# A change to a kernel

A Trainium2 kernel in raw Bass. Each change is traced through the code before it is run; then its result is given, and at the end why.

## The inputs

From the reference program:

~~~python
D_MODEL = 1024
BATCH = 1
SEQ = 256
DEPTH = 1
RET_HEADS = 4
RET_QK_DIM = 128
RET_V_DIM = 256
RET_CHUNK = 128
ROPE_BASE = 10000.0
MOBA_HEADS = 8
MOBA_HEAD_DIM = 128
MOBA_BLOCK = 256
MOBA_TOPK = 3
MOBA_Q_CHUNK = 16
D_FF = 2816
CONV_WIDTH = 3
NORM_EPS = 1e-6
RET_QK = RET_HEADS * RET_QK_DIM
RET_V = RET_HEADS * RET_V_DIM
MOBA_W = MOBA_HEADS * MOBA_HEAD_DIM
IN_SPLITS = (RET_QK, RET_QK, RET_V, RET_V, MOBA_W, MOBA_W, MOBA_W)
D_IN = RET_QK * 2 + RET_V * 2 + MOBA_W * 3
kernel_name = "hybrid_retention_moba_convffn"
_drawn_inputs = setup_inputs
def setup_inputs(seed: int = 0) -> dict:
    key = jax.random.key(seed)
    ks = jax.random.split(key, 18)
    f32 = jnp.float32
    def nrm(k, shape, fan_in):
        return jax.random.normal(k, shape, f32) * (fan_in ** -0.5)
    def gain(k, shape):
        return 1.0 + 0.02 * jax.random.normal(k, shape, f32)
    def small(k, shape):
        return 0.02 * jax.random.normal(k, shape, f32)
    L = DEPTH
    return {
        "x": jax.random.normal(ks[0], (BATCH, SEQ, D_MODEL), f32),
        "attn_norm": gain(ks[1], (L, D_MODEL)),
        "w_in": nrm(ks[2], (L, D_MODEL, D_IN), D_MODEL),
        "ret_norm_gain": gain(ks[3], (L, RET_V)),
        "ret_norm_bias": small(ks[4], (L, RET_V)),
        "moba_q_gain": gain(ks[5], (L, MOBA_HEAD_DIM)),
        "moba_k_gain": gain(ks[6], (L, MOBA_HEAD_DIM)),
        "w_ret_o": nrm(ks[7], (L, RET_V, D_MODEL), RET_V),
        "w_moba_o": nrm(ks[8], (L, MOBA_W, D_MODEL), MOBA_W),
        "w_gate": nrm(ks[9], (L, D_MODEL, 2 * D_MODEL), D_MODEL),
        "b_gate": small(ks[10], (L, 2 * D_MODEL)),
        "w_out": nrm(ks[11], (L, D_MODEL, D_MODEL), D_MODEL),
        "ffn_norm": gain(ks[12], (L, D_MODEL)),
        "w_up": nrm(ks[13], (L, D_MODEL, 2 * D_FF), D_MODEL),
        "conv_w": nrm(ks[14], (L, CONV_WIDTH, 2 * D_FF), CONV_WIDTH),
        "conv_b": small(ks[15], (L, 2 * D_FF)),
        "w_down": nrm(ks[16], (L, D_FF, D_MODEL), D_FF),
    }
def setup_inputs(seed=0):
    import zlib
    import numpy as np
    out = dict(_drawn_inputs(seed))
    spreads = {}
    factors = {'attn_norm': 3.532,
     'ret_norm_gain': 8.0,
     'ret_norm_bias': 8.0,
     'moba_q_gain': 8.0,
     'moba_k_gain': 8.0,
     'b_gate': 8.0,
     'ffn_norm': 12.365,
     'conv_b': 12.013}
    for name, (base, spread) in spreads.items():
        noise = np.random.default_rng([zlib.crc32(name.encode()), seed]).standard_normal(out[name].shape)
        drawn = base * np.exp(spread * noise) if base else spread * noise
        out[name] = __import__('jax').numpy.asarray(drawn.astype(out[name].dtype))
    for name, factor in factors.items():
        out[name] = (out[name] * factor).astype(out[name].dtype)
    return out
~~~

## The kernel

This version passes the check below. Parts that the changes do not touch are left out, as marked.

~~~python
import math
import numpy as np
import concourse.bass as bass
from concourse import mybir
from contextlib import ExitStack
P = 128
SEQ, D = 256, 1024
NT = SEQ // P
KT = D // P
RET_HEADS, RET_QK, RET_V = 4, 128, 256
MOBA_HEADS, HEAD = 8, 128
D_FF = 2816
EPS = 1e-6
BLOCK_COLS = 512
HALF_ELEMS = 2048
SLOTS = 4
SHIFT = 8
UP_COLS = 256
UP_BLOCKS = D_FF // UP_COLS
DOWN_HALVES = D_FF // P // 2
WARM_UP = 7
X_PIECES = ((0, 1), (1, 2), (2, 4), (4, 8))
QK_SCALE = 1.0 / math.sqrt(HEAD)
MASKED = -3.0e38
# ... lines 25 to 27 left out
TOKEN_BLOCKS = (V_R0, V_R1, Q_M0, Q_M1, K_M0, K_M1, V_M0, V_M1, OUT0, OUT1, UP0)
DOWN_FIRST_HALF = 2 * (UP0 + UP_BLOCKS)
OUT_PIECES = ((0, 0, 512), (0, 512, 1024), (1, 0, 512), (1, 512, 768), (1, 768, 1024))
HALVES = DOWN_FIRST_HALF + DOWN_HALVES
UNITS = {}
# ... lines 33 to 37 left out
def unit(name, j):
    return UNITS[name][0] + j
COL_Q_GAIN, COL_K_GAIN, COL_RET_GAIN, COL_RET_BIAS, COL_GATE_BIAS, COL_CONV = 0, 1, 2, 10, 18, 34
CONV_COLS = 16 * UP_BLOCKS
COLS = COL_CONV + CONV_COLS
def hybrid_layer(nc, x, x_chan0, x_chan1, x_chan2, x_chan3, weights, gain_row_in, cols, ident_in, mask_in, rotary_in, decay_in, out):
# ... lines 44 to 46 left out
    ALU = mybir.AluOpType
    ACT = mybir.ActivationFunctionType
    x_view = x.rearrange("(t p) d -> p t d", p=P)
    out_view = out.rearrange("(t p) d -> p t d", p=P)
    with ExitStack() as ctx:
        def sb(name, shape, dt=f32):
            return ctx.enter_context(nc.sbuf_tensor(name, shape, dt))
        def sem(name):
            return ctx.enter_context(nc.semaphore(name))
# ... lines 56 to 103 left out
        PAD = 2
# ... lines 105 to 109 left out
        discard = a_hi[:, 2 * KT:2 * KT + 4, :].rearrange("p k (i c) -> p (k i) c", c=P)
        prod = area[:, 6144:7168].rearrange("p (b m s) -> p b m s", b=2, m=2)
        x_tok = xs[:, :].rearrange("p (t d) -> p t d", t=NT)
        x_t = xs[:, :].rearrange("p (k s) -> p k s", k=KT)
        hn_t = area[:, 2048:4096].rearrange("p (k s) -> p k s", k=KT)
        y_tok = ys[:, :].rearrange("p (t d) -> p t d", t=NT)
        qn = xs[:, :].rearrange("p (b t d) -> p b t d", b=2, t=NT)
        ret_probs = xs[:, 0:1536].rearrange("p (h s) -> p h s", h=4)
        probs = [xs[:, 0:1536].rearrange("p (h s) -> p h s", h=4),
                 ys[:, 0:1536].rearrange("p (h s) -> p h s", h=4)]
        merged = ys[:, :].rearrange("p (k s) -> p k s", k=KT)
        planes, turned = ([part.bitcast(u16).rearrange(form, t=NT, w=2, h=4) for part in parts] for form, parts in (
            ("p (t w h c) -> p t w h c", (area[:, 4096:5120], ys[:, 0:1024])),
            ("p (t w h s) -> p t w h s", (area[:, 5120:6144], ys[:, 1024:2048]))))
        bank = [ctx.enter_context(nc.psum_tensor(f"bank{i}", [P, 512], f32)) for i in range(8)]
        raw_loaded = [sem(f"raw_loaded{r}") for r in range(SLOTS)]
        raw_start = [sem(f"raw_start{i}") for i in range(SLOTS - 1 + 3)]
        x_chan_loaded = [sem(f"x_chan_loaded{c}") for c in range(len(X_PIECES))]
        xg_hi_ready = sem("xg_hi_ready")
        xg_lo_ready = sem("xg_lo_ready")
        hn_ready = sem("hn_ready")
        warm_done = sem("warm_done")
        hi_ready = sem("hi_ready")
        lo_ready = sem("lo_ready")
        piece_hi = sem("piece_hi")
        piece_lo = sem("piece_lo")
        half_used = sem("half_used")
        bank_read = [sem(f"bank_read{s}") for s in range(2)]
        unit_made = sem("unit_made")
        unit_read = [sem(f"unit_read{k}") for k in range(4)]
        x_loaded = [sem(f"x_loaded{t}") for t in range(NT)]
        ident_loaded = sem("ident_loaded")
        rotary_loaded = sem("rotary_loaded")
        tables_loaded = sem("tables_loaded")
        x_again = sem("x_again")
        gain2_loaded = sem("gain2_loaded")
        zeros_ready = sem("zeros_ready")
        sums_x = [sem(f"sums_x{t}") for t in range(NT)]
        inv_x_ready = sem("inv_x_ready")
        h_hi_ready = sem("h_hi_ready")
        h_ready = sem("h_ready")
        rot_ready = sem("rot_ready")
        v_hi_ready = sem("v_hi_ready")
        ret_p_hi_ready = sem("ret_p_hi_ready")
        ret_p_split = sem("ret_p_split")
        gn_stats_ready = sem("gn_stats_ready")
        gn_rstd_ready = sem("gn_rstd_ready")
        sums_qk = sem("sums_qk")
        inv_qk_ready = sem("inv_qk_ready")
        ret_affine = sem("ret_affine")
        ret_gated = sem("ret_gated")
        ret_hi_ready = sem("ret_hi_ready")
        ret_split = sem("ret_split")
        neg_max_ready = sem("neg_max_ready")
        exp_done = sem("exp_done")
        probs_ready = sem("probs_ready")
        attn_hi_ready = sem("attn_hi_ready")
        merged_ready = sem("merged_ready")
        merged_hi_ready = sem("merged_hi_ready")
        merged_split = sem("merged_split")
        out_summed = sem("out_summed")
        sums_x2 = sem("sums_x2")
        inv_x2_ready = sem("inv_x2_ready")
        xn2_ready = sem("xn2_ready")
        up_summed = sem("up_summed")
        h2_hi_ready = sem("h2_hi_ready")
        pads_ready = sem("pads_ready")
        up_tok_ready = sem("up_tok_ready")
        up_in_ready = sem("up_in_ready")
        conv_gate_done = sem("conv_gate_done")
        silu_done = sem("silu_done")
        prod_ready = sem("prod_ready")
        a_hi_ready = sem("a_hi_ready")
        a_split = sem("a_split")
        piece_summed = sem("piece_summed")
        last_columns_added = sem("last_columns_added")
        out_ready = sem("out_ready")
        stored = sem("stored")
        planes_ready = sem("planes_ready")
        heads_turned = [[sem(f"heads_turned{i}{t}") for t in range(NT)] for i in range(2)]
        heads_joined = sem("heads_joined")
        gains_ready = sem("gains_ready")
        k_scaled = sem("k_scaled")
        dve_step = sem("dve_step")
        pool_step = sem("pool_step")
        def ubank(u):
            return bank[4 + u % 4]
        def wait_unit_read(eng, u):
            eng.wait_ge(unit_read[u % 4], u // 4 + 1)
        def wait_bank_read(eng, b, j):
            eng.wait_ge(bank_read[b % 2], 2 * (b // 2) + j + 1)
        def block_bank(b, j):
            return bank[2 * (b % 2) + j]
        def w_parts(n, r=None):
            r = n % SLOTS if r is None else r
            if isinstance(n, int):
                moving = n // 2 in TOKEN_BLOCKS or n >= DOWN_FIRST_HALF + 2
            else:
                moving = False
            first = SHIFT if moving else 0
            return [w_pair[r][:, first + HALF_ELEMS * i:first + HALF_ELEMS * i + HALF_ELEMS] for i in range(2)]
        block = ctx.enter_context(nc.Block())
        @block.sync
        def _(sp):
            def load_quarters(r, q0, q1, done):
                part = weights[r, 32 * q0:32 * q1, :].rearrange("g (s c) -> (g s) c", c=512 * (q1 - q0))
                sp.dma_start(raw[r][:, 512 * q0:512 * q1], part).then_inc(done, 16)
            def load_x_chan(c, piece):
                k0, k1 = X_PIECES[c]
                a, z = 2 * KT + SEQ * k0 if k0 else 0, 2 * KT + SEQ * k1
                sp.dma_start(x_head[:, a:z], piece).then_inc(x_chan_loaded[c], 16)
            load_x_chan(0, x_chan0)
            load_quarters(0, 0, 1, raw_start[0])
            load_x_chan(1, x_chan1)
            load_quarters(0, 1, 2, raw_start[1])
            load_x_chan(2, x_chan2)
            load_quarters(0, 2, 3, raw_start[2])
            load_quarters(0, 3, 4, raw_loaded[0])
            load_x_chan(3, x_chan3)
            for r in range(1, SLOTS):
                load_quarters(r, 0, 2, raw_start[r + 2])
                load_quarters(r, 2, 4, raw_loaded[r])
                if r == 2:
                    for t in range(NT):
                        sp.dma_start(y_tok[:, t, :], x_view[:, t, :]).then_inc(x_loaded[t], 16)
            sp.dma_start(ident[:, :], ident_in).then_inc(ident_loaded, 16)
            for r in range(SLOTS):
                sp.wait_ge(lo_ready, r + 1)
                sp.dma_start(raw[r][:, :], weights[SLOTS + r]).then_inc(raw_loaded[r], 16)
                if r == 0:
                    sp.dma_start(rotary, rotary_in).then_inc(rotary_loaded, 16)
                if r == SLOTS - 1:
                    sp.dma_start(decay, decay_in).then_inc(tables_loaded, 16)
                    sp.dma_start(mask[:, :], mask_in).then_inc(tables_loaded, 16)
                    sp.dma_start(col[:, :], cols).then_inc(tables_loaded, 16)
            def turn_heads(q):
                for t in range(NT):
                    sp.wait_ge(planes_ready, 2 * q + t + 1)
                    if q % 2:
                        sp.wait_ge(heads_joined, 2 * (q - 1) + t + 1)
                    for w in range(2):
                        for h in range(4):
                            sp.dma_start(turned[q // 2][:, t, w, h, :], planes[q // 2][:, t, w, h, :], transpose=True)\
                                .then_inc(heads_turned[q % 2][t], 16)
            ROUNDS = (HALVES - SLOTS) // SLOTS
            TURN_LAST = 2 * K_M1 + 9
            for n in range(2 * SLOTS, TURN_LAST + 1):
                sp.wait_ge(lo_ready, n - SLOTS + 1)
                sp.dma_start(raw[n % SLOTS][:, :], weights[n]).then_inc(raw_loaded[n % SLOTS], 16)
                if n >= 2 * Q_M0 + 9 and n % 2:
                    turn_heads((n - 9) // 2 - Q_M0)
            with sp.Fori(TURN_LAST // SLOTS, ROUNDS) as i:
                for r in range(SLOTS):
                    sp.wait_ge(lo_ready, i * SLOTS + (r + 1))
                    sp.dma_start(raw[r][:, :], weights[i * SLOTS + (r + SLOTS)]).then_inc(raw_loaded[r], 16)
            for n in range(SLOTS * (ROUNDS + 1), HALVES):
                sp.wait_ge(lo_ready, n - SLOTS + 1)
                sp.dma_start(raw[n % SLOTS][:, :], weights[n]).then_inc(raw_loaded[n % SLOTS], 16)
            for q, (t, c0, c1) in enumerate(OUT_PIECES):
                sp.wait_ge(out_ready, q + 1)
                sp.dma_start(out_view[:, t, c0:c1], y_tok[:, t, c0:c1]).then_inc(stored, 16)
            sp.wait_ge(stored, 16 * len(OUT_PIECES))
        @block.gpsimd
        def _(pool):
            done = [0]
            def step(ins):
                done[0] += 1
                ins.then_inc(pool_step, 1)
                pool.wait_ge(pool_step, done[0])
            def inv_sqrt(dst, src, factor, width):
                step(nc.gpsimd.tensor_scalar(dst, src, factor, EPS, ALU.mult, ALU.add))
                return nc.gpsimd.tensor_tensor(dst, dst, neg_half[:, 0:width], ALU.pow)
            def split_words(q):
                for t in range(NT):
                    wait_bank_read(pool, Q_M0 + q, t)
                    if q % 2:
                        pool.wait_ge(heads_turned[0][t], 16 * 8 * (q // 2 + 1))
                    elif q:
                        pool.wait_ge(unit_made, unit("ret_t1", 1) + 1)
                    nc.gpsimd.tensor_copy(planes[q // 2][:, t].rearrange("p w h c -> p w (h c)"),
                                          qn[:, q % 2, t].bitcast(u16).rearrange("p (c w) -> p w c", w=2))\
                        .then_inc(planes_ready, 1)
            nc.gpsimd.memset(w_parts(SLOTS - 1)[1][:, 0:P].bitcast(f32), 0.0).then_inc(zeros_ready, 1)
            step(nc.gpsimd.memset(neg_half[:, :], -0.5))
            for t in range(NT):
                pool.wait_ge(sums_x[t], 1)
                inv_sqrt(inv_x[:, t:t + 1], ss_x[:, t:t + 1], 1.0 / D, 1).then_inc(inv_x_ready, 1)
            pool.wait_ge(gn_stats_ready, 1)
            inv_sqrt(gn_rstd[:, :], gn_mv[:, :, 1], 1.0, 8).then_inc(gn_rstd_ready, 1)
            for q in range(4):
                pool.wait_ge(sums_qk, 2 * (q + 1))
                inv_sqrt(inv_qk[:, q, :], ss_qk[:, q, :], 1.0 / HEAD, 8).then_inc(inv_qk_ready, 1)
                split_words(q)
            nc.gpsimd.tensor_tensor(col[:, COL_K_GAIN:COL_K_GAIN + 1], col[:, COL_K_GAIN:COL_K_GAIN + 1],
                                    col[:, COL_Q_GAIN:COL_Q_GAIN + 1], ALU.mult).then_inc(gains_ready, 1)
            pool.wait_ge(unit_made, unit("probs0", 3) + 1)
            pool.dma_start(x_tok, x_view).then_inc(x_again, 16)
            pool.dma_start(gain_row, gain_row_in.partition_broadcast(P)).then_inc(gain2_loaded, 16)
            for t in range(NT):
                pool.wait_ge(sums_x2, 2 * t + 1)
                step(nc.gpsimd.tensor_scalar(inv_x2[:, t:t + 1], ss_x2[:, 2 * t:2 * t + 1], 1.0 / D, EPS,
                                             ALU.mult, ALU.add))
                pool.wait_ge(sums_x2, 2 * t + 2)
                step(nc.gpsimd.tensor_scalar(inv_x2[:, t:t + 1], ss_x2[:, 2 * t + 1:2 * t + 2], 1.0 / D,
                                             inv_x2[:, t:t + 1], ALU.mult, ALU.add))
                nc.gpsimd.tensor_tensor(inv_x2[:, t:t + 1], inv_x2[:, t:t + 1], neg_half[:, 0:1], ALU.pow)\
                    .then_inc(inv_x2_ready, 1)
        @block.tensor
        def _(pe):
            mm = nc.tensor.matmul
            def wait_bank_free(b):
                if b >= 2:
                    wait_bank_read(pe, b - 2, 1)
            def start_unit(name, j):
                u = unit(name, j)
                if u >= 4:
                    wait_unit_read(pe, u - 4)
                return ubank(u)
            def token_half(out_banks, n, tiles, first, last):
                hi, lo = (w.rearrange("p (k c) -> p k c", k=4) for w in w_parts(n))
                for kk, t in [(kk, t) for kk in range(4) for t in range(NT)]:
                    k = tiles[kk]
                    s_hi, s_lo = (part[:, k, P * t:P * t + P] for part in (h_hi, h_lo))
                    o = out_banks[t][:, :]
                    mm(o, s_hi, hi[:, kk, :], start=(first and kk == 0), stop=False)
                    mm(o, s_hi, lo[:, kk, :], start=False, stop=False)
                    ins = mm(o, s_lo, hi[:, kk, :], start=False, stop=(last and kk == 3))
                return ins
            def first_half(b, h):
                n = 2 * b + h
                out_banks = [block_bank(b, t)[:, :] for t in range(NT)]
                hi, lo = (w.rearrange("p (k c) -> p k c", k=4) for w in w_parts(n))
                for kk in range(4):
                    k = 4 * h + kk
                    pe.wait_ge(piece_hi, 4 * n + kk + 1)
                    if b == V_R0:
                        pe.wait_ge(xg_hi_ready, k + 1)
                    for t in range(NT):
                        mm(out_banks[t], xg_hi[:, k, P * t:P * t + P], hi[:, kk, :], start=(k == 0), stop=False)
                    if b == V_R0:
                        pe.wait_ge(xg_lo_ready, k + 1)
                    for t in range(NT):
                        mm(out_banks[t], xg_lo[:, k, P * t:P * t + P], hi[:, kk, :], start=False, stop=False)
                    if kk < 3:
                        pe.wait_ge(piece_lo, 3 * n + kk + 1)
                    else:
                        pe.wait_ge(lo_ready, n + 1)
                    for t in range(NT):
                        ins = mm(out_banks[t], xg_hi[:, k, P * t:P * t + P], lo[:, kk, :], start=False,
                                 stop=(k == KT - 1))
                ins.then_inc(half_used, 1)
            def token_block(b):
                for h in range(2):
                    n = 2 * b + h
                    pe.wait_ge(lo_ready, n + 1)
                    if h == 0:
                        wait_bank_free(b)
                    token_half([block_bank(b, t) for t in range(NT)], n, range(4 * h, 4 * h + 4), h == 0, h == 1)\
                        .then_inc(half_used, 1)
            def channel_half(banks, n, slot, r_hi, r_lo, h):
                hi, lo = (w.rearrange("p (k c) -> p k c", k=4) for w in w_parts(n, slot))
                for m in range(4):
                    o = banks[m // 2][:, SEQ * (m % 2):SEQ * (m % 2) + SEQ]
                    for kk in range(4):
                        k = 4 * h + kk
                        s_hi, s_lo = hi[:, kk, P * m:P * m + P], lo[:, kk, P * m:P * m + P]
                        mm(o, s_hi, r_hi[:, k, :], start=(k == 0 and m % 2 == 0), stop=False)
                        mm(o, s_hi, r_lo[:, k, :], start=False, stop=False)
                        ins = mm(o, s_lo, r_hi[:, k, :], start=False, stop=(k == KT - 1 and m % 2 == 1))
                return ins
            def channel_block(b, r_hi, r_lo, between=None):
                for h in range(2):
                    n = 2 * b + h
                    pe.wait_ge(lo_ready, n + 1)
                    if b == G_R0:
                        pe.wait_ge(h_ready, h + 1)
                    if h == 0:
                        wait_bank_free(b)
                    channel_half([block_bank(b, 0), block_bank(b, 1)], n, n % SLOTS, r_hi, r_lo, h)\
                        .then_inc(half_used, 1)
                    if h == 0 and between:
                        between()
            def transposes(name, j, pieces):
                o = start_unit(name, j)
                for c, piece in enumerate(pieces):
                    ins = nc.tensor.transpose(o[:, P * c:P * c + P], piece, ident[:, :])
                ins.then_inc(unit_made, 1)
            pe.wait_ge(zeros_ready, 1)
            zeros = w_parts(SLOTS - 1)[1][:, 0:P]
            zeros_4 = zeros.unsqueeze(1).broadcast_to([P, 4, P])
            def keep_warm(count):
                for _ in range(count):
                    ins = mm(bank[7][:, :].rearrange("p (b c) -> p b c", b=4), zeros, zeros_4, start=True, stop=True)
                return ins
            keep_warm(WARM_UP).then_inc(warm_done, 1)
            def inv_rows():
                pe.wait_ge(ident_loaded, 16)
                pe.wait_ge(inv_x_ready, NT)
                o = start_unit("inv_row", 0)
                for t in range(NT):
                    ins = mm(o[:, P * t:P * t + P], inv_x[:, t:t + 1].broadcast_to([P, P]), ident[:, :],
                             start=(t == 0), stop=(t == NT - 1))
                ins.then_inc(unit_made, 1)
            def tail_ret_scores():
                for h in range(RET_HEADS):
                    if h == 0:
                        pe.wait_ge(rot_ready, 4)
                    o = start_unit("ret_scores", h)
                    mm(o[:, 0:SEQ], kr_t[:, h, 0:P], qr_t[:, h, :], start=True, stop=False)
                    mm(o[:, SEQ:SEQ + P], kr_t[:, h, P:SEQ], qr_t[:, h, P:SEQ], start=False, stop=True)\
                        .then_inc(unit_made, 1)
            def split_product(o, stationary, moving, start, stop):
                (s_hi, s_lo), (m_hi, m_lo) = stationary, moving
                mm(o, s_hi, m_hi, start=start, stop=False)
                mm(o, s_hi, m_lo, start=False, stop=False)
                return mm(o, s_lo, m_hi, start=False, stop=stop)
            def tail_ret_out():
                wait_bank_read(pe, V_R0, 1)
                wait_bank_read(pe, V_R1, 1)
                for h in range(RET_HEADS):
                    pe.wait_ge(ret_p_split, h + 1)
                    o = start_unit("ret_out", h)
                    v0, v1 = ([part[:, t, h, :] for part in v_r] for t in range(NT))
                    p0, p1, p2 = ([part[:, h, P * c:P * c + P] for part in ret_p] for c in range(3))
                    split_product(o[:, 0:RET_V], p0, v0, True, False)
                    split_product(o[:, RET_V:2 * RET_V], p1, v0, False, False)
                    split_product(o[:, RET_V:2 * RET_V], p2, v1, False, True).then_inc(unit_made, 1)
            def tail_ret_transpose(g):
                for j in range(2):
                    i = 2 * g + j
                    wait_unit_read(pe, unit("ret_out", i))
                    transposes(f"ret_t{g}", j,
                               [y_tok[:, t, P * k:P * k + P] for k in (2 * i, 2 * i + 1) for t in range(NT)])
            def tail_scores(g):
                for j in range(4):
                    h = 4 * g + j
                    if j == 0:
                        pe.wait_ge(heads_joined, 2 * g + 2)
                        pe.wait_ge(k_scaled, NT * (g + 1))
                    o = start_unit(f"scores{g}", j)
                    mm(o[:, 0:P], qm_t[:, h, 0:P], km_t[:, h, 0:P], start=True, stop=False)
                    mm(o[:, P:P + SEQ], qm_t[:, h, P:SEQ], km_t[:, h, :], start=False, stop=True)\
                        .then_inc(unit_made, 1)
            def tail_probs(g):
                for j in range(4):
                    pe.wait_ge(probs_ready, 4 * g + j + 1)
                    transposes(f"probs{g}", j, [probs[g][:, j, P * c:P * c + P] for c in range(3)])
# ... lines 457 to 503 left out
            def one_tile(o, n, t, kh, first, last, after=None):
                hi, lo = (w.rearrange("p (k c) -> p k c", k=4) for w in w_parts(n))
                for kk in range(4):
                    k = 4 * kh + kk
                    s_hi, s_lo = (part[:, k, P * t:P * t + P] for part in (h_hi, h_lo))
                    mm(o, s_hi, hi[:, kk, :], start=(first and kk == 0), stop=False)
                    mm(o, s_hi, lo[:, kk, :], start=False, stop=False)
                    ins = mm(o, s_lo, hi[:, kk, :], start=False, stop=(last and kk == 3))
                    if after and kk == 1:
                        after()
                return ins
            def h2_transposes(t):
                for kh in range(2):
                    pe.wait_ge(xn2_ready, 2 * t + kh + 1)
                    transposes(f"h2_t{t}", kh, [y_tok[:, t, P * k:P * k + P] for k in range(4 * kh, 4 * kh + 4)])
            def up_transposes(t):
                pe.wait_ge(up_tok_ready, t + 1)
                transposes("up_chan", t, [y_tok[:, t, P * m:P * m + P] for m in range(4)])
# ... lines 522 to 549 left out
            def up_half(b, n, free, slot, jj, h):
                pe.wait_ge(lo_ready, n + 1)
                if h == 0:
                    pe.wait_ge(bank_read[jj], free)
                channel_half([bank[2 * jj], bank[2 * jj + 1]], n, slot, h_hi, h_lo, h).then_inc(half_used, 1)
# ... lines 555 to 597 left out
        def _(act):
            A = nc.scalar.activation
            nc.scalar.preload_act_table(ACT.Square)
            def split(n, r=None, count=None):
                r = n % SLOTS if r is None else r
                act.wait_ge(raw_loaded[r], 16 * (n // SLOTS + 1) if count is None else count)
                if not isinstance(n, int) or n >= SLOTS:
                    act.wait_ge(half_used, n - (SLOTS - 1))
                A(w_parts(n, r)[0], raw[r][:, :], ACT.Copy).then_inc(hi_ready, 1)
            def split_quarter(n, q):
                if q == (2 if n else 3):
                    act.wait_ge(raw_loaded[n], 16)
                elif q == 0 or n == 0:
                    act.wait_ge(raw_start[n + 2 if n else q], 16)
                c = slice(512 * q, 512 * q + 512)
                A(w_parts(n)[0][:, c], raw[n][:, c], ACT.Copy).then_inc(piece_hi, 1)
            def xg_high(k):
                A(xg_hi[:, k, :], x_t[:, k, :], ACT.Identity, scale=gain_col[:, k:k + 1]).then_inc(xg_hi_ready, 1)
# ... lines 616 to 627 left out
            def copy_block(b, dst):
                for t in range(NT):
                    act.wait_ge(half_used, 2 * b + 2)
                    A(dst(t), block_bank(b, t)[:, :], ACT.Copy).then_inc(bank_read[b % 2], 1)
            def ret_values_high(b):
                for t in range(NT):
                    act.wait_ge(half_used, 2 * b + 2)
                    act.wait_ge(inv_x_ready, t + 1)
                    h = 2 * (b - V_R0)
                    A(v_r[0][:, t, h:h + 2, :], block_bank(b, t)[:, :].rearrange("p (h d) -> p h d", h=2), ACT.Identity,
                      scale=inv_x[:, t:t + 1]).then_inc(v_hi_ready, 1)
            def ret_probs_high():
                for h in range(RET_HEADS):
                    wait_unit_read(act, unit("ret_scores", h))
                    A(ret_p[0][:, h, :], ret_probs[:, h, :], ACT.Copy).then_inc(ret_p_hi_ready, 1)
            def h_high():
                for kh in range(2):
                    k = slice(4 * kh, 4 * kh + 4)
                    if kh == 0:
                        act.wait_ge(hn_ready, 1)
                    else:
                        wait_unit_read(act, unit("inv_row", 0))
                    A(h_hi[:, k, :], hn_t[:, k, :], ACT.Copy).then_inc(h_hi_ready, 1)
            def scale_keys(g):
                act.wait_ge(gains_ready, 1)
                for t in range(NT):
                    act.wait_ge(heads_joined, 2 * (2 + g) + t + 1)
                    part = km_t[:, 4 * g:4 * g + 4, P * t:P * t + P]
                    A(part, part, ACT.Identity, scale=col[:, COL_K_GAIN:COL_K_GAIN + 1]).then_inc(k_scaled, 1)
            def silu_gates(b):
                act.wait_ge(half_used, 2 * b + 2)
                for j in range(2):
                    k = 4 * (b - G_R0) + 2 * j
                    A(g_t[:, k:k + 2, :], block_bank(b, j)[:, :].rearrange("p (m s) -> p m s", m=2), ACT.Silu)\
                        .then_inc(bank_read[b % 2], 1)
            def square_heads(b):
                act.wait_ge(half_used, 2 * b + 2)
                if b > Q_M0:
                    act.wait_ge(sums_qk, 2 * (b - Q_M0))
                for t in range(NT):
                    for h in range(4):
                        ins = A(discard[:, 4 * t + h, :], block_bank(b, t)[:, HEAD * h:HEAD * h + HEAD], ACT.Square,
                                accum_out=ss_qk[:, b - Q_M0, 4 * t + h:4 * t + h + 1])
                    ins.then_inc(sums_qk, 1)
            def sigmoid_gates(b, first, bias):
                act.wait_ge(half_used, 2 * b + 2)
                for j in range(2):
                    if first == GATE_M0:
                        wait_bank_read(act, RET_O1, 1)
                    for i in range(2):
                        k = 4 * (b - first) + 2 * j + i
                        c = COL_GATE_BIAS + bias + k
                        ins = A(gates[:, k, :], block_bank(b, j)[:, SEQ * i:SEQ * i + SEQ], ACT.Sigmoid,
                                bias=col[:, c:c + 1])
                    ins.then_inc(bank_read[b % 2], 1)
# ... lines 683 to 695 left out
            def exps(g):
                act.wait_ge(neg_max_ready, g + 1)
                for j in range(4):
                    for c, (lo_c, hi_c) in enumerate(((0, P), (P, P + SEQ))):
                        i = 8 * g + 2 * j + c
                        ins = A(probs[g][:, j, lo_c:hi_c], probs[g][:, j, lo_c:hi_c], ACT.Exp, scale=QK_SCALE,
                                bias=neg_max[:, i:i + 1], accum_out=row_sum[:, i:i + 1])
                ins.then_inc(exp_done, 1)
            def probs_read(g):
                for j in range(4):
                    u = unit(f"probs{g}", j)
                    act.wait_ge(unit_made, u + 1)
                    A(probs_t[:, 4 * g + j, :], ubank(u)[:, 0:3 * P], ACT.Copy).then_inc(unit_read[u % 4], 1)
            def attn_read(g):
                for j in range(2):
                    u = unit(f"moba_out{g}", j)
                    k = KT + 4 * g + 2 * j
                    act.wait_ge(unit_made, u + 1)
                    A(a_hi[:, k:k + 2, :], ubank(u)[:, :].rearrange("p (m s) -> p m s", m=2), ACT.Copy)\
                        .then_inc(attn_hi_ready, 1)
            def merged_high(b):
                for j in range(2):
                    i = 2 * (b - MOBA_O0) + j
                    act.wait_ge(merged_ready, i + 1)
                    A(h_hi[:, 2 * i:2 * i + 2, :], merged[:, 2 * i:2 * i + 2, :], ACT.Copy).then_inc(merged_hi_ready, 1)
            def square_x2(t, c):
                wait_bank_read(act, OUT0 + c, t)
                A(y_tok[:, t, 512 * c:512 * c + 512], x_tok[:, t, 512 * c:512 * c + 512], ACT.Square,
                  accum_out=ss_x2[:, 2 * t + c:2 * t + c + 1]).then_inc(sums_x2, 1)
            def h2_high(t):
                for kh in range(2):
                    u = unit(f"h2_t{t}", kh)
                    act.wait_ge(unit_made, u + 1)
                    A(h_hi[:, 4 * kh:4 * kh + 4, P * t:P * t + P],
                      ubank(u)[:, :].rearrange("p (k s) -> p k s", k=4), ACT.Copy).then_inc(h2_hi_ready, 1)
            def up_tok_read(t):
                if t == 0:
                    act.wait_ge(up_summed, 1)
                else:
                    act.wait_ge(half_used, 2 * UP0 + 2)
                A(y_tok[:, t, 0:512], block_bank(UP0, t)[:, :], ACT.Copy).then_inc(up_tok_ready, 1)
# ... lines 737 to 791 left out
            def up_silu(jj, read):
                act.wait_ge(conv_gate_done, read)
                A(conv[:, jj, 0:2, :], conv[:, jj, 0:2, :], ACT.Silu).then_inc(silu_done, 1)
            def up_high(jj, k, ready):
                act.wait_ge(prod_ready, ready)
                A(a_hi[:, k, :], prod[:, jj, :, :], ACT.Copy).then_inc(a_hi_ready, 1)
# ... lines 798 to 818 left out
            split(2 * UP0 + 6)
            up_high(1, slice(2, 4), 2)
            split(2 * UP0 + 7)
            with act.Fori(1, UP_BLOCKS // 2) as i:
                for jj in range(2):
                    up_read(jj, i * 4 + (2 * UP0 + 2 * jj + 2), i * 2 + (jj - 1),
                            i * 2 + (jj + 1), lambda c: col[:, bass.ds(i * 32 + (COL_CONV + 16 * jj + c), 1)])
                    r = 2 * jj
                    split(i * 4 + (2 * UP0 + 4 + r), r, i * 16 + 16 * ((2 * UP0 + 4) // SLOTS + 1))
                    up_high(jj, bass.ds(i * 4 + 2 * jj, 2), i * 2 + (jj + 1))
                    r = 2 * jj + 1
                    split(i * 4 + (2 * UP0 + 4 + r), r, i * 16 + 16 * ((2 * UP0 + 4) // SLOTS + 1))
            b = UP_BLOCKS - 1
            up_read(0, DOWN_FIRST_HALF, b - 1, b + 1,
                    lambda c: col[:, COL_CONV + 16 * b + c:COL_CONV + 16 * b + c + 1])
            up_high(0, slice(2 * b, 2 * b + 2), b + 1)
            for n in range(DOWN_FIRST_HALF + 2, HALVES):
                split(n)
        @block.vector
        def _(dve):
            tt = nc.vector.tensor_tensor
            ts = nc.vector.tensor_scalar
            stt = nc.vector.scalar_tensor_tensor
            done = [0]
            def step(ins):
                done[0] += 1
                ins.then_inc(dve_step, 1)
                dve.wait_ge(dve_step, done[0])
            def split(n, r=None):
                r = n % SLOTS if r is None else r
                dve.wait_ge(hi_ready, n - 3)
                hi, lo = w_parts(n, r)
                tt(lo, raw[r][:, :], hi.bitcast(f32), ALU.subtract).then_inc(lo_ready, 1)
            def split_quarter(n, q):
                dve.wait_ge(piece_hi, 4 * n + q + 1)
                c = slice(512 * q, 512 * q + 512)
                hi, lo = w_parts(n)
                tt(lo[:, c], raw[n][:, c], hi[:, c].bitcast(f32), ALU.subtract)\
                    .then_inc(piece_lo if q < 3 else lo_ready, 1)
            def xg_low(k):
                dve.wait_ge(xg_hi_ready, k + 1)
                stt(out=xg_lo[:, k, :], in0=x_t[:, k, :], scalar=gain_col[:, k:k + 1], in1=xg_hi[:, k, :].bitcast(f32),
                    op0=ALU.mult, op1=ALU.subtract).then_inc(xg_lo_ready, 1)
            def scale_tables():
                u = unit("inv_row", 0)
                dve.wait_ge(unit_made, u + 1)
                dve.wait_ge(rotary_loaded, 16)
                for table in (cos_t, sin_t):
                    ins = tt(table, table, ubank(u)[:, 0:SEQ], ALU.mult)
                step(ins)
            def normalise():
                u = unit("inv_row", 0)
                for k in range(KT):
                    ins = stt(out=hn_t[:, k, :], in0=x_t[:, k, :], scalar=gain_col[:, k:k + 1], in1=ubank(u)[:, 0:SEQ],
                              op0=ALU.mult, op1=ALU.mult)
                    if k == 3:
                        ins.then_inc(hn_ready, 1)
                ins.then_inc(unit_read[u % 4], 1)
            def h_low():
                for kh in range(2):
                    k = slice(4 * kh, 4 * kh + 4)
                    dve.wait_ge(h_hi_ready, kh + 1)
                    tt(h_lo[:, k, :], hn_t[:, k, :], h_hi[:, k, :].bitcast(f32), ALU.subtract).then_inc(h_ready, 1)
                dve.wait_ge(h_ready, 2)
            for c, (k0, k1) in enumerate(X_PIECES):
                dve.wait_ge(x_chan_loaded[c], 16)
                for k in range(k0, k1):
                    xg_low(k)
                    split_quarter(k // 4, k % 4)
            for n in (2, 3):
                if n == 3:
                    dve.wait_ge(warm_done, 1)
                for q in range(4):
                    split_quarter(n, q)
            def rotate(b):
                dve.wait_ge(half_used, 2 * b + 2)
                half = RET_QK // 2
                tmp = ys[:, 0:512].rearrange("p (h s) -> p h s", h=2)
                def spread(table, a, z):
                    return table[a:z, :].unsqueeze(1).broadcast_to([z - a, 2, SEQ])
                for j in range(2):
                    ps = block_bank(b, j)[:, :].rearrange("p (h s) -> p h s", h=2)
                    dst = (qr_t if b == Q_R else kr_t)[:, 2 * j:2 * j + 2, :]
                    tt(dst, ps, spread(cos_t, 0, P), ALU.mult)
                    tt(tmp[0:half], ps[half:P], spread(sin_t, half, P), ALU.mult)
                    tt(tmp[half:P], ps[0:half], spread(sin_t, 0, half), ALU.mult).then_inc(bank_read[b % 2], 1)
                    wait_bank_read(dve, b, j)
                    tt(dst, dst, tmp, ALU.add).then_inc(rot_ready, 1)
                    dve.wait_ge(rot_ready, 2 * (b - Q_R) + j + 1)
            def decays():
                dve.wait_ge(tables_loaded, 48)
                for h in range(RET_HEADS):
                    u = unit("ret_scores", h)
                    dve.wait_ge(unit_made, u + 1)
                    tt(ret_probs[:, h, :], ubank(u)[:, 0:3 * P], decay[:, 3 * P * h:3 * P * h + 3 * P], ALU.mult)\
                        .then_inc(unit_read[u % 4], 1)
            def ret_probs_low():
                for h in range(RET_HEADS):
                    dve.wait_ge(ret_p_hi_ready, h + 1)
                    tt(ret_p[1][:, h, :], ret_probs[:, h, :], ret_p[0][:, h, :].bitcast(f32), ALU.subtract)\
                        .then_inc(ret_p_split, 1)
            def ret_values_low(b):
                for t in range(NT):
                    dve.wait_ge(v_hi_ready, 2 * (b - V_R0) + t + 1)
                    h = 2 * (b - V_R0)
                    stt(out=v_r[1][:, t, h:h + 2, :], in0=block_bank(b, t)[:, :].rearrange("p (h d) -> p h d", h=2),
                        scalar=inv_x[:, t:t + 1], in1=v_r[0][:, t, h:h + 2, :].bitcast(f32),
                        op0=ALU.mult, op1=ALU.subtract).then_inc(bank_read[b % 2], 1)
            def group_stats():
                for h in range(RET_HEADS):
                    dve.wait_ge(unit_made, unit("ret_out", h) + 1)
                    for t in range(NT):
                        ins = nc.vector.bn_stats(gn_stats[:, 2 * h + t, :],
                                                 ubank(unit("ret_out", h))[:, RET_V * t:RET_V * t + RET_V])
                step(ins)
                for i in range(8):
                    ins = nc.vector.bn_aggr(gn_mv[:, i, :], gn_stats[:, i, :])
                ins.then_inc(gn_stats_ready, 1)
                dve.wait_ge(gn_stats_ready, 1)
            def group_norm():
                dve.wait_ge(gn_rstd_ready, 1)
                for h in range(RET_HEADS):
                    u = unit("ret_out", h)
                    for t in range(NT):
                        i = 2 * h + t
                        ins = ts(y_tok[:, t, RET_V * h:RET_V * h + RET_V], ubank(u)[:, RET_V * t:RET_V * t + RET_V],
                                 gn_mv[:, i, 0:1], gn_rstd[:, i:i + 1], ALU.subtract, ALU.mult)
                    ins.then_inc(unit_read[u % 4], 1)
            def qk_norm(b):
                q = b - Q_M0
                dve.wait_ge(inv_qk_ready, q + 1)
                if q >= 2:
                    dve.wait_ge(planes_ready, 2 * (q - 2) + 2)
                for t in range(NT):
                    tt(qn[:, q % 2, t].rearrange("p (h d) -> p h d", h=4),
                       block_bank(b, t)[:, :].rearrange("p (h d) -> p h d", h=4),
                       inv_qk[:, q, 4 * t:4 * t + 4].unsqueeze(2).broadcast_to([P, 4, HEAD]), ALU.mult)\
                        .then_inc(bank_read[b % 2], 1)
            def join_words(q):
                for t in range(NT):
                    dve.wait_ge(heads_turned[q % 2][t], 16 * 8 * (q // 2 + 1))
                    dst = (qm_t if q < 2 else km_t)[:, 4 * (q % 2):4 * (q % 2) + 4, P * t:P * t + P]
                    nc.vector.tensor_copy(dst.bitcast(u16).rearrange("p h (s w) -> p w h s", w=2), turned[q // 2][:, t])\
                        .then_inc(heads_joined, 1)
            def ret_gate(g):
                for j in range(2 * g, 2 * g + 2):
                    wait_unit_read(dve, unit(f"ret_t{g}", j % 2))
                    k = slice(2 * j, 2 * j + 2)
                    tt(ret_t[:, k, :], ret_t[:, k, :], g_t[:, k, :], ALU.mult).then_inc(ret_gated, 1)
            def ret_low(g):
                for j in range(2 * g, 2 * g + 2):
                    k = slice(2 * j, 2 * j + 2)
                    dve.wait_ge(ret_hi_ready, j + 1)
                    tt(a_lo[:, k, :], ret_t[:, k, :], a_hi[:, k, :].bitcast(f32), ALU.subtract).then_inc(ret_split, 1)
            def masked_max(g):
                for j in range(4):
                    u = unit(f"scores{g}", j)
                    dve.wait_ge(unit_made, u + 1)
                    for c, (lo_c, hi_c) in enumerate(((0, P), (P, P + SEQ))):
                        i = 8 * g + 2 * j + c
                        ins = nc.vector.tensor_tensor_reduce(
                            out=probs[g][:, j, lo_c:hi_c], in0=ubank(u)[:, lo_c:hi_c],
                            in1=mask[:, 2 * P - (hi_c - lo_c):2 * P], scale=1.0, scalar=MASKED,
                            op0=ALU.add, op1=ALU.max, accum_out=row_max[:, i:i + 1])
                    ins.then_inc(unit_read[u % 4], 1)
                wait_unit_read(dve, unit(f"scores{g}", 3))
                ts(neg_max[:, 8 * g:8 * g + 8], row_max[:, 8 * g:8 * g + 8], -QK_SCALE, None, ALU.mult)\
                    .then_inc(neg_max_ready, 1)
            def normalise_probs(g):
                dve.wait_ge(exp_done, g + 1)
                step(nc.vector.reciprocal(inv_sum[:, 8 * g:8 * g + 8], row_sum[:, 8 * g:8 * g + 8]))
                for j in range(4):
                    for c, (lo_c, hi_c) in enumerate(((0, P), (P, P + SEQ))):
                        i = 8 * g + 2 * j + c
                        ins = ts(probs[g][:, j, lo_c:hi_c], probs[g][:, j, lo_c:hi_c], inv_sum[:, i:i + 1], None,
                                 ALU.mult)
                    ins.then_inc(probs_ready, 1)
            def attn_low(g):
                for j in range(2):
                    u = unit(f"moba_out{g}", j)
                    k = slice(KT + 4 * g + 2 * j, KT + 4 * g + 2 * j + 2)
                    dve.wait_ge(attn_hi_ready, 2 * g + j + 1)
                    tt(a_lo[:, k, :], ubank(u)[:, :].rearrange("p (m s) -> p m s", m=2), a_hi[:, k, :].bitcast(f32),
                       ALU.subtract).then_inc(unit_read[u % 4], 1)
            def gate_ret(b):
                dve.wait_ge(half_used, 2 * b + 2)
                if b == RET_O0:
                    dve.wait_ge(unit_made, unit("probs1", 3) + 1)
                    wait_bank_read(dve, GATE_R0, 1)
                    wait_bank_read(dve, GATE_R1, 1)
                for j in range(2):
                    k = slice(4 * (b - RET_O0) + 2 * j, 4 * (b - RET_O0) + 2 * j + 2)
                    tt(merged[:, k, :], block_bank(b, j)[:, :].rearrange("p (m s) -> p m s", m=2), gates[:, k, :],
                       ALU.mult).then_inc(bank_read[b % 2], 1)
                wait_bank_read(dve, b, 1)
            def gate_moba(b):
                dve.wait_ge(half_used, 2 * b + 2)
                if b == MOBA_O0:
                    wait_bank_read(dve, GATE_M0, 1)
                    wait_bank_read(dve, GATE_M1, 1)
                for j in range(2):
                    i = 2 * (b - MOBA_O0) + j
                    k = slice(2 * i, 2 * i + 2)
                    tt(gates[:, k, :], block_bank(b, j)[:, :].rearrange("p (m s) -> p m s", m=2), gates[:, k, :],
                       ALU.mult).then_inc(bank_read[b % 2], 1)
                    wait_bank_read(dve, b, j)
                    tt(merged[:, k, :], merged[:, k, :], gates[:, k, :], ALU.add).then_inc(merged_ready, 1)
                for j in range(2):
                    i = 2 * (b - MOBA_O0) + j
                    k = slice(2 * i, 2 * i + 2)
                    dve.wait_ge(merged_hi_ready, i + 1)
                    tt(h_lo[:, k, :], merged[:, k, :], h_hi[:, k, :].bitcast(f32), ALU.subtract)\
                        .then_inc(merged_split, 1)
            def residual(t, c):
                if t == 0:
                    dve.wait_ge(out_summed, c + 1)
                else:
                    dve.wait_ge(half_used, 2 * OUT0 + 3 + c)
                if (t, c) == (0, 0):
                    dve.wait_ge(x_again, 16)
                tt(x_tok[:, t, 512 * c:512 * c + 512], block_bank(OUT0 + c, t)[:, :],
                   x_tok[:, t, 512 * c:512 * c + 512], ALU.add).then_inc(bank_read[c], 1)
            def normalise2(t):
                if t == 0:
                    dve.wait_ge(gain2_loaded, 16)
                dve.wait_ge(inv_x2_ready, t + 1)
                for c in range(2):
                    stt(out=y_tok[:, t, 512 * c:512 * c + 512], in0=x_tok[:, t, 512 * c:512 * c + 512],
                        scalar=inv_x2[:, t:t + 1], in1=gain_row[:, 512 * c:512 * c + 512],
                        op0=ALU.mult, op1=ALU.mult).then_inc(xn2_ready, 1)
            def h2_low(t):
                for kh in range(2):
                    u = unit(f"h2_t{t}", kh)
                    dve.wait_ge(h2_hi_ready, 2 * t + kh + 1)
                    part = (slice(None), slice(4 * kh, 4 * kh + 4), slice(P * t, P * t + P))
                    tt(h_lo[part], ubank(u)[:, :].rearrange("p (k s) -> p k s", k=4), h_hi[part].bitcast(f32),
                       ALU.subtract).then_inc(unit_read[u % 4], 1)
            first = {
                V_R1: lambda: ret_values_low(V_R1),
                Q_R: lambda: rotate(Q_R), K_R: lambda: rotate(K_R),
                G_R0: decays, G_R1: group_stats,
                V_M1: lambda: masked_max(0), GATE_R0: lambda: masked_max(1),
                RET_O0: lambda: attn_low(0), RET_O1: lambda: (gate_ret(RET_O1), attn_low(1)),
                MOBA_O0: lambda: gate_moba(MOBA_O0), MOBA_O1: lambda: gate_moba(MOBA_O1),
            }
            second = {
                V_R0: lambda: (ret_values_low(V_R0), scale_tables()), V_R1: lambda: (normalise(), h_low()),
                G_R0: ret_probs_low,
                G_R1: group_norm,
                Q_M0: lambda: qk_norm(Q_M0), Q_M1: lambda: (qk_norm(Q_M1), ret_gate(0), ret_low(0)),
                K_M0: lambda: (qk_norm(K_M0), ret_gate(1), ret_low(1)),
                K_M1: lambda: qk_norm(K_M1),
                V_M1: lambda: normalise_probs(0), GATE_R0: lambda: normalise_probs(1),
                RET_O0: lambda: gate_ret(RET_O0),
            }
            for b in range(OUT0):
                if b == MOBA_O1:
                    split(2 * b + 4)
                first.get(b, lambda: None)()
                if b != MOBA_O1:
                    split(2 * b + 4)
                second.get(b, lambda: None)()
                split(2 * b + 5)
                if Q_M1 <= b <= V_M0:
                    join_words(b - Q_M1)
            residual(0, 0)
            residual(0, 1)
            normalise2(0)
            split(2 * UP0)
            split(2 * UP0 + 1)
            residual(1, 0)
            h2_low(0)
            residual(1, 1)
            normalise2(1)
            h2_low(1)
            split(2 * UP0 + 2)
            split(2 * UP0 + 3)
            for jj in range(2):
                nc.vector.memset(u_in[:, jj, :, 0:PAD], 0.0).then_inc(pads_ready, 1)
            dve.wait_ge(pads_ready, 2)
            def up_conv(jj, read, silu, conv_col, conv_steps):
# ... lines 1100 to 1113 left out
            def up_low(jj, k, ready):
                dve.wait_ge(a_hi_ready, ready)
                tt(a_lo[:, k, :], prod[:, jj, :, :], a_hi[:, k, :].bitcast(f32), ALU.subtract).then_inc(a_split, 1)
# ... lines 1117 to 1152 left out
def _block_halves(w, columns):
    m = w[:, columns].reshape(2, 4, P, BLOCK_COLS).transpose(0, 2, 1, 3)
    return [m[0].reshape(P, HALF_ELEMS), m[1].reshape(P, HALF_ELEMS)]
def _columns(v):
    return v.reshape(-1, P).T
# ... lines 1158 to 1191 left out
def kernel(x, attn_norm, w_in, ret_norm_gain, ret_norm_bias, moba_q_gain, moba_k_gain, w_ret_o, w_moba_o,
# ... lines 1193 to 1214 left out
    args = [nc.dram_tensor(k, v.shape, mybir.dt.from_np(v.dtype), kind="ExternalInput").ap()
            for k, v in arrays.items()]
    out = nc.dram_tensor("out_dram", (SEQ, D), mybir.dt.float32, kind="ExternalOutput").ap()
# ... lines 1218 to 1221 left out
~~~

## The check

Each version is built for the chip and then run in the instruction-level simulator with its race detector on. The run must end, and the outputs must be finite and agree with the reference within bounds. A version can fail by a data race, a semaphore race, a deadlock, NaN or inf, wrong values, a read of memory that it has not written, or a refusal by the build. The simulator fills memory that was never written with NaN and refuses most reads of bytes that still belong to an earlier tile.

## Change 1, to the kernel above

~~~diff
--- before.py
+++ after.py
@@ -247,10 +247,7 @@
                     sp.wait_ge(planes_ready, 2 * q + t + 1)
                     if q % 2:
                         sp.wait_ge(heads_joined, 2 * (q - 1) + t + 1)
-                    for w in range(2):
-                        for h in range(4):
-                            sp.dma_start(turned[q // 2][:, t, w, h, :], planes[q // 2][:, t, w, h, :], transpose=True)\
-                                .then_inc(heads_turned[q % 2][t], 16)
+                    sp.dma_start(turned[q // 2][:, t].rearrange("p w h s -> p (w h) s"), planes[q // 2][:, t].rearrange("p w h c -> p (w h c)"), transpose=True).then_inc(heads_turned[q % 2][t], 16)
             ROUNDS = (HALVES - SLOTS) // SLOTS
             TURN_LAST = 2 * K_M1 + 9
             for n in range(2 * SLOTS, TURN_LAST + 1):
@@ -283,7 +280,7 @@
                 for t in range(NT):
                     wait_bank_read(pool, Q_M0 + q, t)
                     if q % 2:
-                        pool.wait_ge(heads_turned[0][t], 16 * 8 * (q // 2 + 1))
+                        pool.wait_ge(heads_turned[0][t], 16 * (q // 2 + 1))
                     elif q:
                         pool.wait_ge(unit_made, unit("ret_t1", 1) + 1)
                     nc.gpsimd.tensor_copy(planes[q // 2][:, t].rearrange("p w h c -> p w (h c)"),
@@ -956,7 +953,7 @@
                         .then_inc(bank_read[b % 2], 1)
             def join_words(q):
                 for t in range(NT):
-                    dve.wait_ge(heads_turned[q % 2][t], 16 * 8 * (q // 2 + 1))
+                    dve.wait_ge(heads_turned[q % 2][t], 16 * (q // 2 + 1))
                     dst = (qm_t if q < 2 else km_t)[:, 4 * (q % 2):4 * (q % 2) + 4, P * t:P * t + P]
                     nc.vector.tensor_copy(dst.bitcast(u16).rearrange("p h (s w) -> p w h s", w=2), turned[q // 2][:, t])\
                         .then_inc(heads_joined, 1)
~~~

### Trace

1. Hunks in order.
 - `turn_heads`: eight DMA transposes per (q, t), each [128,128] u16, become one. Its destination is `turned[q // 2][:, t]` viewed as [128, 8, 128]; its source is `planes[q // 2][:, t]` viewed as [128, 1024]. The increment is one +16 on `heads_turned[q % 2][t]`.
 - `split_words`: the wait on `heads_turned[0][t]` drops from `16 * 8 * (q // 2 + 1)` to `16 * (q // 2 + 1)`.
 - `join_words`: the same drop on `heads_turned[q % 2][t]`.

2. Shapes of the new operands. `planes[0]` is `area[:, 4096:5120]`, 1024 fp32 columns, so 2048 u16 as (t w h c) = 2·2·4·128. Fixing t leaves 1024 adjacent u16, so `"p w h c -> p (w h c)"` merges dims whose strides are 512, 128 and 1. `turned[0]` is `area[:, 5120:6144]` with the same layout, and `p (w h) s` merges strides 512 and 128 into eight steps of 128. Partition stays in dim 0 on both sides. For q = 2 and 3 the buffers are `ys[:, 0:1024]` and `ys[:, 1024:2048]`. Source and destination are disjoint in each case, and t = 1 starts 2048 bytes after t = 0.

3. Are these legal for a transposing DMA? The Trainium skill's DMA page asks for issue from SP or ACT, an SBUF destination, a 2-byte dtype, a partition count that is a multiple of 16, and 32-byte alignment. The queue is SP, the dtype u16, and there are 128 partitions. Block offsets are multiples of 256 bytes within regions starting at multiples of 4096 bytes inside their tensors. No cast or accumulate is present. Element counts agree: 128·1024 in, 128·8·128 out.

4. Does each element land where the eight calls put it? Before, `turned[c, w, h, s] = planes[s, w, h, c]`. The transpose of [128, 1024] has 1024 rows r = 512w + 128h + c, each of 128 values s. With eight 128-row blocks laid in the middle dim, r = 128n + c goes to partition c, block n = 4w + h, which is the old result. If the rows were instead dealt as r = 8c + n, the heads would be scrambled. The skill does not say how a 3-D destination is filled; it describes tile-wise transposition, and 128-row blocks are the reading that fits a destination of 128 partitions with 128 contiguous values per block. This remains the one point that printed lines do not settle.

5. Counts. `turn_heads` runs for odd n from `2 * Q_M0 + 9` to `2 * K_M1 + 9`, giving q = 0, 1, 2, 3. `heads_turned[0][t]` gets 16 at q = 0 and 32 at q = 2; `heads_turned[1][t]` gets 16 at q = 1 and 32 at q = 3. `join_words(0)` and `(1)` wait for 16, `(2)` and `(3)` for 32. Pool waits for 16 at q = 1 and 32 at q = 3. Every threshold is reached, and each needs the whole DMA.

6. Could two in-flight DMAs fill one threshold? The q = 2 transposes need `planes_ready` 5 and 6. Pool issues those after its q = 1 wait on `heads_turned[0][t] >= 16`, and after `wait_bank_read` of K_M0, which DVE supplies in `qk_norm(K_M0)`. DVE ran `join_words(0)` in iteration Q_M1, earlier. For index 1, q = 3 needs `qk_norm(K_M1)`, after `join_words(1)` at the end of iteration K_M0. So each semaphore holds one DMA in flight at a time.

7. Is `planes` overwritten while it is being read? At q = 1, Pool writes `planes[0][:, t]` only after `heads_turned[0][t]` reaches 16, the full completion of the only reader of that half. At q = 3 the threshold is 32. For q = 2 the buffer changes to `ys`, guarded by the untouched `ret_t1` wait.

8. Is `turned` overwritten before it is joined? At q = 1, SP still waits for `heads_joined >= t + 1`, and at q = 3 for `4 + t + 1`. The join of q reads all of `turned[q // 2][:, t]`, now written by a single DMA whose full count it awaits.

9. Progress and stream exclusivity. The position of `turn_heads` among the weight loads is unaltered, and its remaining waits keep their values. The removed loop held no waits. All transposes still issue from SP, so the skill's warning about two transposing streams does not arise. Descriptor count falls well short of 65,535 per engine on any tile-wise split.

10. Forecast: ordering and counts close on every q and t. The riskiest access is the merged destination `turned[...]` as [128, 8, 128]. Its bytes are exactly the old ones, and its consumer is held by `heads_turned ... 16 * (q // 2 + 1)`. The residue is how the merged transpose is accepted and filled; a refusal or permuted heads would come from there. A pass is the likelier end.

Verdict before the run: it passes the check (chance of passing: 75 in 100).

### Result

The version passed the check.

## Why change 1 passed

A near version was refused by the build:

~~~text
AssertionError: DMA transpose output [[16384, 128], [1, 512]] ([step, size] per dimension) must address, in order, exactly what the instruction writes: on each of 128 partitions, 4 run(s) of 128 consecutive elements, one per 128 source columns. Each run starts 0 elements after the one before: the output's middle step rounded toward 0 to a multiple of 16, or 0 with no middle dimension or one of size 1. A contiguous [128, 4, 128] output always matches.
  line 1216, in kernel: hybrid_layer(nc, *args, out)
  line 212, in hybrid_layer: @block.sync
  line 258, in _: turn_heads((n - 9) // 2 - Q_M0)
[cut]
~~~

From that version to this one:

~~~diff
--- before.py
+++ after.py
@@ -248,6 +248,5 @@
                     if q % 2:
                         sp.wait_ge(heads_joined, 2 * (q - 1) + t + 1)
-                    for w in range(2):
-                        sp.dma_start(turned[q // 2][:, t, w].rearrange("p h s -> p (h s)"), planes[q // 2][:, t, w].rearrange("p h c -> p (h c)"), transpose=True).then_inc(heads_turned[q % 2][t], 64)
+                    sp.dma_start(turned[q // 2][:, t].rearrange("p w h s -> p (w h) s"), planes[q // 2][:, t].rearrange("p w h c -> p (w h c)"), transpose=True).then_inc(heads_turned[q % 2][t], 16)
             ROUNDS = (HALVES - SLOTS) // SLOTS
             TURN_LAST = 2 * K_M1 + 9
@@ -282,5 +281,5 @@
                     wait_bank_read(pool, Q_M0 + q, t)
                     if q % 2:
-                        pool.wait_ge(heads_turned[0][t], 16 * 8 * (q // 2 + 1))
+                        pool.wait_ge(heads_turned[0][t], 16 * (q // 2 + 1))
                     elif q:
                         pool.wait_ge(unit_made, unit("ret_t1", 1) + 1)
@@ -955,5 +954,5 @@
             def join_words(q):
                 for t in range(NT):
-                    dve.wait_ge(heads_turned[q % 2][t], 16 * 8 * (q // 2 + 1))
+                    dve.wait_ge(heads_turned[q % 2][t], 16 * (q // 2 + 1))
                     dst = (qm_t if q < 2 else km_t)[:, 4 * (q % 2):4 * (q % 2) + 4, P * t:P * t + P]
                     nc.vector.tensor_copy(dst.bitcast(u16).rearrange("p h (s w) -> p w h s", w=2), turned[q // 2][:, t])\
~~~

The place where the merge could most easily have broken is the shape of the destination. One call now moves eight [128, 128] blocks, and the passing line views its output as `turned[q // 2][:, t].rearrange("p w h s -> p (w h) s")`, which is [128, 8, 128] with a middle step of 128.

The near version merged four blocks per call and flattened the destination with `"p h s -> p (h s)"`, a [128, 512] output. The message states the deciding rule: the output must address on each partition 4 runs of 128 elements, one per 128 source columns. With no middle dimension each run starts 0 elements after the one before, so the flat form does not match; "A contiguous [128, 4, 128] output always matches." The kept middle dimension is the eight-block form of that.

The run order also preserves meaning. Source column 512w + 128h + c goes to partition c, block 4w + h, as the eight calls placed it.

The counts follow the call count. Each (q, t) now raises `heads_turned[q % 2][t]` by 16 once, and both waits became `16 * (q // 2 + 1)`: 16 for q of 0 and 1, 32 for q of 2 and 3. The near version's two increments of 64 matched its waits of 128 and 256.

On a chip. No chip run of this version is shown, and a pass in the simulator leaves that open.

The trace in hindsight. The forecast was right. Step 4 decided it: it named the kept middle dimension and the 128-row blocks, though as a guess about the fill. The near message confirms that fill: one run per 128 source columns. The result settles the doubt in step 10, acceptance and permuted heads. Step 5 recounts: 16 and 32 on each index, both waits matched. Steps 6 to 8 hold: the q = 1 and q = 3 writes of `planes` wait for the full count of the preceding transpose, and SP's `heads_joined` thresholds are 1, 2 and 5, 6. Step 9's descriptor remark rests on an assumed split.

To carry over. When several DMA transposes are merged into one, check that the destination keeps a middle dimension stepping one 128-element run per 128 source columns, and that every wait on the semaphore is rescaled to the new number of increments.
